# Expert weight stream of the MoE layer: two chunks per transfer, with the ring buffers, their semaphores and the host layout regrouped to match

A Trainium2 kernel in raw Bass, reviewed for correctness before it was run.

## The reference

~~~python
import jax
import jax.numpy as jnp
from jax import lax
import numpy as np
D_MODEL = 1024
BATCH = 1
SEQ = 256
DEPTH = 2
N_META = 16
LEAD = 128
PAD = LEAD - N_META
Q_BLOCK = 128
CHUNK = 64
EPS = 1e-6
NEG_INF = -1e30
MLA_HEADS = 8
MLA_Q_LORA = 256
MLA_KV_LORA = 128
MLA_NOPE = 64
MLA_ROPE = 32
MLA_V = 64
MLA_QK = MLA_NOPE + MLA_ROPE
MLA_VW = MLA_HEADS * MLA_V
ROPE_THETA = 10000.0
GLA_HEADS = 4
GLA_DK = 64
GLA_DV = 128
GLA_KW = GLA_HEADS * GLA_DK
GLA_VW = GLA_HEADS * GLA_DV
GLA_GATE_RANK = 16
GLA_GATE_NORM = 16.0
HGRN_HEADS = 4
HGRN_DK = 128
HGRN_DV = 128
HGRN_KW = HGRN_HEADS * HGRN_DK
HGRN_VW = HGRN_HEADS * HGRN_DV
N_BRANCH = 3
IN_SPLITS = (MLA_Q_LORA, MLA_KV_LORA, MLA_ROPE, GLA_KW, GLA_KW, GLA_VW, GLA_GATE_RANK, GLA_VW, HGRN_KW, HGRN_KW, HGRN_VW, HGRN_VW, N_BRANCH * D_MODEL)
IN_COLS = sum(IN_SPLITS)
D_FF = 2816
N_EXPERTS = 8
TOP_K = 2
D_EXPERT = 3584
MOE_BLOCK = 128
N_DENSE = (DEPTH + 1) // 2
N_MOE = DEPTH // 2
kernel_name = 'hybrid_mla_gla_hgrn2_moe_block'
def rmsnorm(x, g):
    xf = x.astype(jnp.float32)
    y = xf * lax.rsqrt(jnp.mean(xf * xf, axis=-1, keepdims=True) + EPS)
    return (y * g.astype(jnp.float32)).astype(x.dtype)
def rope(x, pos):
    half = x.shape[-1] // 2
    inv = ROPE_THETA ** (-jnp.arange(half, dtype=jnp.float32) / half)
    ang = pos.astype(jnp.float32)[:, None] * inv[None, :]
    cos = jnp.cos(ang)[None, :, None, :]
    sin = jnp.sin(ang)[None, :, None, :]
    xf = x.astype(jnp.float32)
    x1, x2 = xf[..., :half], xf[..., half:]
    return jnp.concatenate([x1 * cos - x2 * sin, x1 * sin + x2 * cos], axis=-1).astype(x.dtype)
def causal_block_attention(q, k, v):
    B, L, H, dq = q.shape
    padw = ((0, 0), (PAD, 0), (0, 0), (0, 0))
    qp, kp, vp = (jnp.pad(t, padw) for t in (q, k, v))
    Lp = L + PAD
    nb = Lp // Q_BLOCK
    key_pos = jnp.arange(Lp)
    key_ok = key_pos >= PAD
    q_blocks = qp.reshape(B, nb, Q_BLOCK, H, dq).transpose(1, 0, 2, 3, 4)
    scale = dq ** -0.5
    def attend(args):
        qb, i = args
        s = jnp.einsum('bqhd,bkhd->bhqk', qb, kp).astype(jnp.float32) * scale
        q_pos = i * Q_BLOCK + jnp.arange(Q_BLOCK)
        mask = (key_pos[None, :] <= q_pos[:, None]) & key_ok[None, :]
        p = jax.nn.softmax(jnp.where(mask, s, NEG_INF), axis=-1).astype(vp.dtype)
        return jnp.einsum('bhqk,bkhd->bqhd', p, vp)
    o = lax.map(attend, (q_blocks, jnp.arange(nb)))
    o = o.transpose(1, 0, 2, 3, 4).reshape(B, Lp, H, v.shape[-1])
    return o[:, PAD:]
def chunk_gated_linear_attention(q, k, v, log_g):
    dtype = v.dtype
    B, L, H, dk = q.shape
    dv = v.shape[-1]
    Lp = L + PAD
    N = Lp // CHUNK
    padw = ((0, 0), (PAD, 0), (0, 0), (0, 0))
    def to_chunks(t):
        return jnp.pad(t.astype(jnp.float32), padw).reshape(B, N, CHUNK, H, t.shape[-1])
    q, k, v, log_g = (to_chunks(t) for t in (q, k, v, log_g))
    b = jnp.cumsum(log_g, axis=2)
    b_ref = b[:, :, CHUNK // 2 - 1:CHUNK // 2]
    b_last = b[:, :, CHUNK - 1:CHUNK]
    causal = jnp.tril(jnp.ones((CHUNK, CHUNK), dtype=bool))
    a = jnp.einsum('bnihd,bnjhd->bnhij', q * jnp.exp(b - b_ref), k * jnp.exp(b_ref - b))
    a = jnp.where(causal, a, 0.0)
    o_intra = jnp.einsum('bnhij,bnjhv->bnihv', a, v)
    d_state = jnp.einsum('bnjhd,bnjhv->bnhdv', k * jnp.exp(b_last - b), v)
    decay = jnp.exp(b_last[:, :, 0])
    def step(S, inp):
        ds_n, dec_n = inp
        return dec_n[..., None] * S + ds_n, S
    _, s_prev = lax.scan(step, jnp.zeros((B, H, dk, dv), jnp.float32),
                         (jnp.moveaxis(d_state, 1, 0), jnp.moveaxis(decay, 1, 0)))
    s_prev = jnp.moveaxis(s_prev, 0, 1)
    o_inter = jnp.einsum('bnihd,bnhdv->bnihv', q * jnp.exp(b), s_prev)
    o = (o_intra + o_inter).reshape(B, Lp, H, dv)[:, PAD:]
    return o.astype(dtype)
def mla_branch(x_dq, x_dkv, x_kr, cq_norm, w_uq, ckv_norm, w_ukv, q_norm, k_norm):
    B, L, _ = x_dq.shape
    pos = jnp.arange(L, dtype=jnp.int32)
    q = (rmsnorm(x_dq, cq_norm) @ w_uq).reshape(B, L, MLA_HEADS, MLA_QK)
    kv = (rmsnorm(x_dkv, ckv_norm) @ w_ukv).reshape(B, L, MLA_HEADS, MLA_NOPE + MLA_V)
    k_rope = jnp.broadcast_to(x_kr[:, :, None, :], (B, L, MLA_HEADS, MLA_ROPE))
    k = jnp.concatenate([kv[..., :MLA_NOPE], k_rope], axis=-1)
    v = kv[..., MLA_NOPE:]
    q = rmsnorm(q, q_norm)
    k = rmsnorm(k, k_norm)
    q = jnp.concatenate([q[..., :MLA_NOPE], rope(q[..., MLA_NOPE:], pos)], axis=-1)
    k = jnp.concatenate([k[..., :MLA_NOPE], rope(k[..., MLA_NOPE:], pos)], axis=-1)
    return causal_block_attention(q, k, v).reshape(B, L, MLA_VW)
def gla_branch(x_q, x_k, x_v, x_gd, x_r, w_g2, b_g, o_norm):
    B, L, _ = x_q.shape
    log_g = jax.nn.log_sigmoid((x_gd @ w_g2 + b_g).astype(jnp.float32)) / GLA_GATE_NORM
    q = x_q.reshape(B, L, GLA_HEADS, GLA_DK) * (GLA_DK ** -0.5)
    k = x_k.reshape(B, L, GLA_HEADS, GLA_DK)
    v = x_v.reshape(B, L, GLA_HEADS, GLA_DV)
    o = chunk_gated_linear_attention(q, k, v, log_g.reshape(B, L, GLA_HEADS, GLA_DK))
    return rmsnorm(o, o_norm).reshape(B, L, GLA_VW) * jax.nn.silu(x_r)
def hgrn2_branch(x_q, x_f, x_i, x_g, lower_bound, o_norm):
    B, L, _ = x_q.shape
    f = lower_bound + (1.0 - lower_bound) * jax.nn.sigmoid(x_f.astype(jnp.float32))
    log_f = jnp.log(f)
    k = 1.0 - f
    q = jax.nn.silu(x_q)
    o = chunk_gated_linear_attention(q.reshape(B, L, HGRN_HEADS, HGRN_DK), k.reshape(B, L, HGRN_HEADS, HGRN_DK),
                                     x_i.reshape(B, L, HGRN_HEADS, HGRN_DV), log_f.reshape(B, L, HGRN_HEADS, HGRN_DK))
    return rmsnorm(o, o_norm).reshape(B, L, HGRN_VW) * jax.nn.silu(x_g)
def swiglu(u, w_gate, w_up, w_down):
    return (jax.nn.silu(u @ w_gate) * (u @ w_up)) @ w_down
def moe_swiglu(u, w_router, b_router, w_gate, w_up, w_down):
    B, L, D = u.shape
    T = B * L
    A = T * TOP_K
    xt = u.reshape(T, D)
    logits = (xt @ w_router + b_router).astype(jnp.float32)
    top_val, top_idx = lax.top_k(logits, TOP_K)
    gate = jax.nn.softmax(top_val, axis=-1)
    e_flat = top_idx.reshape(A)
    tok_flat = jnp.repeat(jnp.arange(T, dtype=jnp.int32), TOP_K)
    order = jnp.argsort(e_flat)
    e_sorted = e_flat[order]
    counts = jnp.bincount(e_flat, length=N_EXPERTS)
    start = jnp.cumsum(counts) - counts
    padded = (counts + MOE_BLOCK - 1) // MOE_BLOCK * MOE_BLOCK
    pend = jnp.cumsum(padded)
    pstart = pend - padded
    dest = pstart[e_sorted] + jnp.arange(A) - start[e_sorted]
    n_blocks = -(-A // MOE_BLOCK) + N_EXPERTS
    P = n_blocks * MOE_BLOCK
    slot_tok = jnp.zeros((P,), jnp.int32).at[dest].set(tok_flat[order])
    slot_w = jnp.zeros((P,), jnp.float32).at[dest].set(gate.reshape(A)[order])
    block_expert = jnp.minimum(jnp.searchsorted(pend, jnp.arange(n_blocks) * MOE_BLOCK, side='right'), N_EXPERTS - 1)
    def expert_block(args):
        tok, e = args
        xb = xt[tok]
        hb = jax.nn.silu(xb @ w_gate[e]) * (xb @ w_up[e])
        return hb @ w_down[e]
    y_slots = lax.map(expert_block, (slot_tok.reshape(n_blocks, MOE_BLOCK), block_expert))
    y_slots = y_slots.reshape(P, D) * slot_w[:, None].astype(u.dtype)
    return jnp.zeros((T, D), u.dtype).at[slot_tok].add(y_slots).reshape(B, L, D)
def setup_inputs(seed: int = 0) -> dict:
    key = jax.random.key(seed)
    keys = iter(jax.random.split(key, 40))
    f32 = jnp.float32
    def w(shape, fan_in):
        return jax.random.normal(next(keys), shape, f32) * (fan_in ** -0.5)
    def gain(shape):
        return 1.0 + 0.02 * jax.random.normal(next(keys), shape, f32)
    def small(shape, s):
        return s * jax.random.normal(next(keys), shape, f32)
    return {
        'x': jax.random.normal(next(keys), (BATCH, SEQ, D_MODEL), f32),
        'meta_tokens': small((N_META, D_MODEL), 1.0),
        'attn_norm': gain((DEPTH, D_MODEL)),
        'w_in': w((DEPTH, D_MODEL, IN_COLS), D_MODEL),
        'mla_cq_norm': gain((DEPTH, MLA_Q_LORA)),
        'w_mla_uq': w((DEPTH, MLA_Q_LORA, MLA_HEADS * MLA_QK), MLA_Q_LORA),
        'mla_ckv_norm': gain((DEPTH, MLA_KV_LORA)),
        'w_mla_ukv': w((DEPTH, MLA_KV_LORA, MLA_HEADS * (MLA_NOPE + MLA_V)), MLA_KV_LORA),
        'mla_q_norm': gain((DEPTH, MLA_QK)),
        'mla_k_norm': gain((DEPTH, MLA_QK)),
        'w_gla_g2': w((DEPTH, GLA_GATE_RANK, GLA_KW), GLA_GATE_RANK),
        'b_gla_g': small((DEPTH, GLA_KW), 0.1),
        'gla_o_norm': gain((DEPTH, GLA_DV)),
        'hgrn_lower_bounds': small((DEPTH, HGRN_KW), 0.1),
        'hgrn_o_norm': gain((DEPTH, HGRN_DV)),
        'w_mla_o': w((DEPTH, MLA_VW, D_MODEL), MLA_VW),
        'w_gla_o': w((DEPTH, GLA_VW, D_MODEL), GLA_VW),
        'w_hgrn_o': w((DEPTH, HGRN_VW, D_MODEL), HGRN_VW),
        'w_out': w((DEPTH, D_MODEL, D_MODEL), D_MODEL),
        'ffn_norm': gain((DEPTH, D_MODEL)),
        'w_ff_gate': w((N_DENSE, D_MODEL, D_FF), D_MODEL),
        'w_ff_up': w((N_DENSE, D_MODEL, D_FF), D_MODEL),
        'w_ff_down': w((N_DENSE, D_FF, D_MODEL), D_FF),
        'w_router': w((N_MOE, D_MODEL, N_EXPERTS), D_MODEL),
        'b_router': small((N_MOE, N_EXPERTS), 0.01),
        'w_exp_gate': w((N_MOE, N_EXPERTS, D_MODEL, D_EXPERT), D_MODEL),
        'w_exp_up': w((N_MOE, N_EXPERTS, D_MODEL, D_EXPERT), D_MODEL),
        'w_exp_down': w((N_MOE, N_EXPERTS, D_EXPERT, D_MODEL), D_EXPERT),
    }
def reference(x, meta_tokens, attn_norm, w_in, mla_cq_norm, w_mla_uq, mla_ckv_norm, w_mla_ukv, mla_q_norm, mla_k_norm,
              w_gla_g2, b_gla_g, gla_o_norm, hgrn_lower_bounds, hgrn_o_norm, w_mla_o, w_gla_o, w_hgrn_o, w_out,
              ffn_norm, w_ff_gate, w_ff_up, w_ff_down, w_router, b_router, w_exp_gate, w_exp_up, w_exp_down):
    B = x.shape[0]
    meta = jnp.broadcast_to(meta_tokens[None].astype(x.dtype), (B, N_META, D_MODEL))
    h = jnp.concatenate([meta, x], axis=1)
    L = h.shape[1]
    lbs = jax.nn.softmax(hgrn_lower_bounds.astype(jnp.float32), axis=0)
    lbs = jnp.cumsum(lbs, axis=0) - lbs[0]
    offsets = np.cumsum(IN_SPLITS)[:-1]
    for layer in range(DEPTH):
        u = rmsnorm(h, attn_norm[layer])
        (mla_dq, mla_dkv, mla_kr, gla_q, gla_k, gla_v, gla_gd, gla_r,
         hgrn_q, hgrn_f, hgrn_i, hgrn_g, gate_logits) = jnp.split(u @ w_in[layer], offsets, axis=-1)
        o_mla = mla_branch(mla_dq, mla_dkv, mla_kr, mla_cq_norm[layer], w_mla_uq[layer], mla_ckv_norm[layer],
                           w_mla_ukv[layer], mla_q_norm[layer], mla_k_norm[layer])
        o_gla = gla_branch(gla_q, gla_k, gla_v, gla_gd, gla_r, w_gla_g2[layer], b_gla_g[layer], gla_o_norm[layer])
        o_hgrn = hgrn2_branch(hgrn_q, hgrn_f, hgrn_i, hgrn_g, lbs[layer], hgrn_o_norm[layer])
        gates = jax.nn.sigmoid(gate_logits).reshape(B, L, N_BRANCH, D_MODEL)
        mixed = (gates[:, :, 0] * (o_mla @ w_mla_o[layer])
                 + gates[:, :, 1] * (o_gla @ w_gla_o[layer])
                 + gates[:, :, 2] * (o_hgrn @ w_hgrn_o[layer]))
        h = h + mixed @ w_out[layer]
        u = rmsnorm(h, ffn_norm[layer])
        if layer % 2 == 0:
            i = layer // 2
            h = h + swiglu(u, w_ff_gate[i], w_ff_up[i], w_ff_down[i])
        else:
            i = layer // 2
            h = h + moe_swiglu(u, w_router[i], b_router[i], w_exp_gate[i], w_exp_up[i], w_exp_down[i])
    return h[:, N_META:]
_drawn_inputs = setup_inputs
def setup_inputs(seed=0):
    import zlib
    import numpy as np
    out = dict(_drawn_inputs(seed))
    spreads = {}
    factors = {'mla_cq_norm': 8.0,
     'mla_ckv_norm': 4.665,
     'mla_q_norm': 6.479,
     'mla_k_norm': 8.0,
     'hgrn_lower_bounds': 16.973,
     'hgrn_o_norm': 3.103,
     'gla_o_norm': 3.77,
     'b_router': 23.187}
    for name, (base, spread) in spreads.items():
        noise = np.random.default_rng([zlib.crc32(name.encode()), seed]).standard_normal(out[name].shape)
        drawn = base * np.exp(spread * noise) if base else spread * noise
        out[name] = jnp.asarray(drawn.astype(out[name].dtype))
    for name, factor in factors.items():
        out[name] = (out[name] * factor).astype(out[name].dtype)
    return out
~~~

## The kernel before

This version passed the check below.

Parts that the change does not touch are left out, as marked.

~~~python
from contextlib import ExitStack
import concourse.bass as bass
import numpy as np
from concourse import mybir
F32, F32R, I32 = mybir.dt.float32, mybir.dt.float32r, mybir.dt.int32
ALU = mybir.AluOpType
ACT = mybir.ActivationFunctionType
AX = mybir.AxisListType
P = 128
D = 1024
KD = D // P
META = 16
SEQ = 256
T = META + SEQ
DEPTH = 2
EPS = 1e-6
NEG = -1e30
GUARD = 40.0
HEADS, NOPE, ROPE, VDIM = 8, 64, 32, 64
QK = NOPE + ROPE
CH = 64
NCH = 5
LP = NCH * CH
OFF = CH - META
GLA_DK = 64
FF = 2816
NF = FF // P
NE = 8
DE = 3584
SWAP = np.roll(np.arange(ROPE), ROPE // 2)
COL = dict(dq=0, dkv=256, kr=384, gq=416, gk=672, gv=928, gd=1440, r=1456,
           hq=1968, hf=2480, hi=2992, hg=3504, gate=4016)
BLOCKS = ((0, META), (META, P), (META + P, P))
RAW, HI, LOOK, LOOK_LO = 6, 4, 3, 2
MRAW = 14
AHEAD = 2
ROWS = 32
N_T = 3
HALVES = (2, 3)
CAPS = tuple(ROWS * n for n in HALVES)
CAP = ROWS * N_T
PAIR_CAP = sum(CAPS)
FIRST_T = (0, HALVES[0])
TILES = sum(HALVES)
NQ = P // ROWS
MAX_PAIRS = 8
DQ = D // NQ
STRIPS = ((0, 1024), (1024, 1024), (2048, 1024), (3072, 512))
WIDE = STRIPS[:-1]
BOTH = 2
HALF_P = P // 2
N_DN = DE // P // 2
def expert_order():
    order, ends = [], []
    for s in range(len(WIDE)):
        for which in range(2):
            order += [(s, which, kt) for kt in range(0, KD, 2)]
            ends.append(len(order) - 1)
    order += [(len(WIDE), BOTH, kt) for kt in range(0, KD, 2)]
    ends += [len(order) - 1] * 2
    return order, ends[0::2], ends[1::2]
GATE_UP, GATE_END, UP_END = expert_order()
GU = len(GATE_UP)
ITEM = GU + N_DN
PAIR = 2 * ITEM
SCATTER_AT = 2
GATHER_AT = 12
TURNED_AT = 16
LOOP_SLOT = 16
MORE = (-1, 64, 128, 192, 1e9), (0, 64, 96, 160, 224)
FEW = (1, 1, 1, 1, 0), (1, -1, 1, 1, 1)
MANY = (0, 0, 0, 0, 0), (0, 1, 0, 0, 0)
STEPS = len(FEW[0])
# ... lines 74 to 86 left out
PCOL = {}
# ... lines 88 to 94 left out
NPAR = param_columns()
# ... lines 96 to 128 left out
def dense_tile(a, layer, kind, i):
# ... lines 130 to 139 left out
    else:
        w = np.asarray(a["w_in"][layer])
        if kind == "gd":
# ... lines 143 to 145 left out
            tile[:, QK:P] = w[:, COL["kr"] + SWAP]
            return tile.reshape(r, P, c).transpose(1, 0, 2).reshape(P, r * c)
        if kind == "v":
            c0 = COL["gv"] + i * P if i < 4 else COL["hi"] + (i - 4) * P
# ... lines 150 to 153 left out
        w = w[:, c0:c0 + P]
    return np.asarray(w).reshape(r, P, c).transpose(1, 0, 2).reshape(P, r * c)
def mla_steps(layer):
    out = [("ss", 0), ("vm", 0)]
# ... lines 158 to 162 left out
def la_steps(layer, unit):
# ... lines 164 to 170 left out
    late = vt + 3 + (unit == 0)
    at += [("kt", 0, late), ("kt", 1, late + 1), ("ds", 0, late + 2), ("ds", 1, late + 3)]
    head = late + 5
    for h in range(0, 4 if unit == 0 else 2, 2):
# ... lines 175 to 178 left out
LATE = dict(ss=(0, 1), vm=(1, 0), qk=(0, 1), nrm=(0, 1), sc=(2, 1), rc=(1, 0), pt=(1, 1), pv=(0, 1),
            gz=(0, 1), scan=(1, 0), mul1=(0, 1), mul2=(1, 0), mul3=(0, 1), vt=(0, 0), kt=(0, 0), o=(0, 1), n=(0, 0))
def build_schedule():
    jobs = []
    side = {}
    for layer in range(DEPTH):
# ... lines 185 to 194 left out
        for n, (_, s, i) in enumerate(heads):
            if s == "nrm" and i % 2 == 0:
                slot = at + n * (end - at) // len(heads)
                side[slot].insert(side[slot].index((layer, s, i)) + 1, (layer, "ks", i))
        for s in mla[len(heads):]:
            side.setdefault(end + s[2] // 2, []).append(s)
# ... lines 201 to 203 left out
        if layer % 2 == 0:
            jobs += ff_jobs(layer)
    order = [(slot, s) for slot in sorted(side) for s in side[slot]]
    shares = dict(pe={}, act={}, dve={})
    for slot, s in order:
        for engine, late in zip(shares, (0, *LATE.get(s[1], (0, 0)))):
            shares[engine].setdefault(slot + late, []).append(s)
    return jobs, shares
def bass_hybrid_trunk(nc, A, out):
    jobs, shares = build_schedule()
    NG = len(jobs)
# ... lines 215 to 230 left out
    PE_PART = {"ss", "vm", "qk", "nrm", "sc", "pt", "pv", "gz", "vt", "kt", "ds", "a", "o", "n"}
    ACT_PART = {"ss", "vm", "qk", "nrm", "sc", "rc", "pt", "ot", "gz", "pre", "scan", "mul1", "mul2", "vt", "kt",
                "o"}
    DVE_PART = {"ss", "qk", "ks", "nrm", "sc", "rc", "pt", "pv", "ot", "gz", "scan", "mul1", "mul2", "mul3", "kt",
                "ds", "a", "o", "n"}
    number = {}
    count = dict(mla=[0, 0, 0], la=[0, 0, 0])
    MLA_NAMES = {"ss", "vm", "qk", "ks", "nrm", "sc", "rc", "pt", "pv", "ot"}
    for e, (engine, have) in enumerate(zip(shares, (PE_PART, ACT_PART, DVE_PART))):
        for slot in sorted(shares[engine]):
            for s in shares[engine][slot]:
                c = count["mla" if s[1] in MLA_NAMES else "la"]
                c[e] += takes(have, s)
# ... lines 244 to 246 left out
    ORDER = {1: 0, 2: 1, 0: 2}
# ... lines 248 to 251 left out
    with ExitStack() as ctx:
        def sb(name, shape, dt=F32, c=ctx):
            return c.enter_context(nc.sbuf_tensor(name, shape, dt))
        def sem(name):
            return ctx.enter_context(nc.semaphore(name))
        bank = [ctx.enter_context(nc.psum_tensor(f"bank{i}", [P, 512], F32)) for i in range(8)]
# ... lines 258 to 260 left out
        C = sb("C", [P, A["consts"].shape[1]])
# ... lines 262 to 283 left out
        UH = sb("UH", [P, KD, T], F32R, mix)
        UL = sb("UL", [P, KD, T], F32R, mix)
        ez = sb("ez", [P, 2, T], c=mix)
        tok = ExitStack()
        OH = sb("OH", [P, 4, T], F32R, tok)
        OL = sb("OL", [P, 4, T], F32R, tok)
        Q, K, G, B, X, QE, KE = (sb(n, [P, 2, LP], c=tok) for n in ("Q", "K", "G", "B", "X", "QE", "KE"))
# ... lines 291 to 293 left out
        VT = sb("VT", [P, 4, T], c=tok)
        V = sb("V", [P, 2, 512], c=tok)
        V0 = sb("V0", [P, 512], c=tok)
        KLT = sb("KLT", [P, 4, 256], c=tok)
        S = sb("S", [P, 4, 4, P], c=tok)
        AT = sb("AT", [P, 2, 3 * P], c=tok)
        AT_RT = sb("AT_RT", [P, 2, T], c=tok)
# ... lines 301 to 303 left out
        O = sb("O", [P, 2, 4, T], c=tok)
# ... lines 305 to 321 left out
        OT = sb("OT", [P, 4, T], c=tok)
        tok.close()
        dense = ExitStack()
        HH = sb("HH", [P, NF, T], F32R, dense)
        HL = sb("HL", [P, NF, T], F32R, dense)
        XH = sb("XH", [P, KD, T], F32R, dense)
        XL = sb("XL", [P, KD, T], F32R, dense)
        dense.close()
        mix.close()
        turned_hs = sb("turned_hs", [P, DE * CAP // P])
        xt = sb("xt", [P, TILES, KD, ROWS])
        utok = sb("utok", [P, 2, D])
        acc = sb("acc", [P, 2, D])
        sg = sb("sg", [P, N_T * DQ])
        hs = sb("hs", [P, N_T * DQ])
        ysb = sb("ysb", [P, TILES, DQ])
        turned_w = sb("turned_w", [P, TILES, SEQ])
        both_w = sb("both_w", [P, TILES, 2, SEQ])
        token_slots = sb("token_slots", [P, P, 2, 2, 2])
        sel = [sb(f"sel{h}", [P, 2, c]) for h, c in enumerate(CAPS)]
        sel_one = sb("sel_one", [P, 2, CAP])
        rt = sb("rt", [P, 20, 2, NE])
        ranks = sb("ranks", [P, 3 * NE])
        over, halves = sb("over", [P, 2, STEPS, NE]), sb("halves", [P, 4, 16])
        plan = sb("plan", [P, 16])
        slot, top = sb("slot", [P, 2, 2]), sb("top", [P, 2, 4])
        slot_w = sb("slot_w", [P, 2, 2, 2])
        row_of = sb("row_of", [P, 8])
        row_r = sb("row_r", [P, 2])
        iit = sb("iit", [1, 16 * 16])
        item_f = sb("item_f", [1, 4, 16])
        it_i = sb("it_i", [1, 16], I32)
        nit_i = sb("nit_i", [1, 2], I32)
        late = sb("late", [P, 192])
        chunk = [sb(f"chunk{i}", [P, 2048]) for i in range(MRAW)]
        MC = sb("MC", [P, A["moe_consts"].shape[1]])
        mc = {}
        at = 0
        for name, n in MOE_CONSTS:
            mc[name] = MC[:, at:at + n]
            at += n
        iota, tri = mc["iota"], mc["tri"]
        slot_rows = nc.dram_tensor("slot_rows", (P, 8), F32, kind="Internal").ap()
        landed = [sem(f"landed{i}") for i in range(RAW)]
        x_landed = [sem(f"x_landed{i}") for i in range(KD // 2)]
        zero_made, pair_added = sem("zero_made"), sem("pair_added")
        ones_landed, const_landed, par_landed, small_landed = (
            sem("ones_landed"), sem("const_landed"), sem("par_landed"), sem("small_landed"))
        small_used = sem("small_used")
        zeroed, sq_added = sem("zeroed"), sem("sq_added")
        hi_made, lo_made = sem("hi_made"), sem("lo_made")
        stream_done = sem("stream_done")
        bank_free = [sem("bank0_free"), sem("bank1_free")]
        norm_sq, norm_sum, norm_r, u_ready = sem("norm_sq"), sem("norm_sum"), sem("norm_r"), sem("u_ready")
        logit_read, exp_made, silu_done = sem("logit_read"), sem("exp_made"), sem("silu_done")
        mix_done, mixed_hi = sem("mix_done"), sem("mixed_hi")
        x_hi, x_ready = sem("x_hi"), sem("x_ready")
        fg_silu = sem("fg_silu")
        f_sig, gate_made = sem("f_sig"), sem("gate_made")
        kr_read, kr_made = sem("kr_read"), sem("kr_made")
        f_ready, lb_exp, lb_sub, lb_ready = sem("f_ready"), sem("lb_exp"), sem("lb_sub"), sem("lb_ready")
        mla_psum, mla_act, mla_dve = sem("mla_psum"), sem("mla_act"), sem("mla_dve")
        la_psum, la_act, la_dve = sem("la_psum"), sem("la_act"), sem("la_dve")
        act_step, dve_step = sem("act_step"), sem("dve_step")
        mlanded = [sem(f"mlanded{i}") for i in range(MRAW)]
        router_landed = sem("router_landed")
        moe_const, turned_u, turned_h = sem("moe_const"), sem("turned_u"), sem("turned_h")
        u_whole, u_hi, u_split = sem("u_whole"), sem("u_hi"), sem("u_split")
        utok_made, acc_loaded = sem("utok_made"), sem("acc_loaded")
        logits_ready, router_diff, router_exp = sem("logits_ready"), sem("router_diff"), sem("router_exp")
        chosen, ranked, items_ready = sem("chosen"), sem("ranked"), sem("items_ready")
        count_ready, ranks_read = sem("count_ready"), sem("ranks_read")
        w_made, slots_made, slots_stored, slots_landed = (
            sem("w_made"), sem("slots_made"), sem("slots_stored"), sem("slots_landed"))
        sel_made, sel_moved, sel_begun = sem("sel_made"), sem("sel_moved"), sem("sel_begun")
        turned_w_made, row_moved, both_made = sem("turned_w_made"), sem("row_moved"), sem("both_made")
        scattered, added, last_scattered, last_added = (
            sem("scattered"), sem("added"), sem("last_scattered"), sem("last_added"))
        x_gathered, x_front, x_back = sem("x_gathered"), sem("x_front"), sem("x_back")
        chunk_done, sg_made, h_made, h_turned = sem("chunk_done"), sem("sg_made"), sem("h_made"), sem("h_turned")
        y_made = sem("y_made")
        out_stored = sem("out_stored")
        class Steps:
            def __init__(self, eng, s):
                self.eng, self.s, self.n = eng, s, 0
            def __call__(self, ins):
                ins.then_inc(self.s, 1)
                self.n += 1
            def wait(self):
                self.eng.wait_ge(self.s, self.n)
        def drained(eng, o):
            eng.wait_ge(bank_free[o % 2], o // 2 + 1)
        def tile_source(layer, kind, i):
            r, c = tile_shape(kind, i)
            return A["w_dense"][place[(layer, kind, i)], :, 0:r * c].rearrange("p (r c) -> p r c", r=r), (r, c)
        def expert_chunk(e, k):
            return A["w_exp"][bass.ds(e, 1), k, :, :].rearrange("o p c -> (o p) c")
        last_out = of_job[-1]["out"]
        norm_before = {g for g, (_, k, i) in enumerate(jobs) if g and i == 0 and k in ("dq", "fg")}
        norm_after = {n + 1: of_job[g]["out"] - KD for n, g in enumerate(sorted(norm_before))}
        norm_after[len(norm_before) + 1] = last_out + 1 - KD
        squares_at = {}
        phase = 0
        for g, (_, kind, i) in enumerate(jobs):
            if kind == "wout" or kind == "fd" and i % 3 == 2:
                m = i if kind == "wout" else i // 3
                phase += m == 0
                if m < KD - 1:
                    squares_at[g + 1] = (phase, m)
        def squares_of_act(phase, m):
            return KD * phase - KD // 2 + m + 1 if phase else m // 2 + 1
        need_u = {g: n for n, g in enumerate(g for g, (_, k, i) in enumerate(jobs)
                                             if i == 0 and k in ("dq", "wout"))}
        whole_before = {0: 0, 2: 1, 3: 2}
        ff_start = {g for g, (_, k, i) in enumerate(jobs) if i == 0 and k == "fg"}
        block = ctx.enter_context(nc.Block())
        @block.sync
        def _(sp):
            def load_chunk(e, k):
                sp.dma_start(chunk[k % MRAW][:], expert_chunk(e, k)).then_inc(mlanded[k % MRAW], 16)
            def first_chunks(g):
                last_wo = J(DEPTH - 1, "wo", 3)
                if g == NG - AHEAD - 1:
                    sp.wait_ge(stream_done, last_wo["part"] + last_wo["parts"])
                    sp.wait_ge(mix_done, 16 * DEPTH)
                    sp.dma_start(MC[:], A["moe_consts"]).then_inc(moe_const, 16)
                if NG - AHEAD - 1 <= g < NG - 1:
                    load_chunk(0, g - (NG - AHEAD - 1))
            for n in range(KD // 2):
                sp.dma_start(hT[:, 2 * n:2 * n + 2, :], A["tokens"][:, 2 * n:2 * n + 2, :]).then_inc(x_landed[n], 16)
            sp.dma_start(par[:], A["params"]).then_inc(par_landed, 16)
            for g, (layer, kind, i) in enumerate(jobs):
                if g == 2:
                    sp.dma_start(C[:, 2 * P:], A["consts"][:, 2 * P:]).then_inc(const_landed, 16)
                if layer == DEPTH - 1 and kind == "r" and i == 0:
                    sp.dma_start(wr[:], A["w_router"][0].rearrange("(k p) e -> p k e", p=P)).then_inc(router_landed, 16)
                    sp.dma_start(brb[:], A["b_router"][0:1, :].broadcast_to([P, NE])).then_inc(router_landed, 16)
                if kind == "gk" and i == 0:
                    if layer:
                        drained(sp, J(layer, "dq", 0)["out"] - 1)
                        drained(sp, J(layer, "dq", 0)["out"] - 2)
                    sp.dma_start(wuq[:], A["w_uq"][layer]).then_inc(small_landed, 16)
                    sp.dma_start(wukv[:], A["w_ukv"][layer]).then_inc(small_landed, 16)
                    sp.dma_start(wg2[:], A["w_gla_g2"][layer]).then_inc(small_landed, 16)
                if g >= RAW:
                    sp.wait_ge(stream_done, of_job[g - RAW]["part"] + of_job[g - RAW]["parts"])
                src, (r, c) = tile_source(layer, kind, i)
                sp.dma_start(raw[g % RAW][:, 0:r * c].rearrange("p (r c) -> p r c", r=r), src).then_inc(landed[g % RAW], 16)
                first_chunks(g)
            for k in range(AHEAD, MRAW):
                load_chunk(0, k)
            for k in range(MRAW, ITEM):
                sp.wait_ge(chunk_done, k - MRAW + 1)
                load_chunk(0, k)
            sp.wait_ge(items_ready, 1)
            sp.wait_ge(count_ready, 2)
            n_before = sp.value_load(nit_i[0:1, 1:2], min_val=0, max_val=MAX_PAIRS - 1)
            with nc.Fori(0, n_before, engines=bass.OrderedEngineSet([sp.engine]), hint_back_edge=True) as i:
                e = sp.value_load(it_i[0:1, bass.ds(i * 2 + 1, 1)], min_val=0, max_val=NE - 1)
                for k in range(ITEM):
                    sp.wait_ge(chunk_done, i * PAIR + (ITEM + k - MRAW + 1))
                    load_chunk(e, k)
                e = sp.value_load(it_i[0:1, bass.ds(i * 2 + 2, 1)], min_val=0, max_val=NE - 1)
                for k in range(ITEM):
                    sp.wait_ge(chunk_done, i * PAIR + (PAIR + k - MRAW + 1))
                    load_chunk(e, k)
            e = sp.value_load(it_i[0:1, bass.ds(n_before * 2 + 1, 1)], min_val=0, max_val=NE - 1)
            for k in range(ITEM):
                sp.wait_ge(chunk_done, n_before * PAIR + (ITEM + k - MRAW + 1))
                load_chunk(e, k)
            for b in range(2):
                sp.wait_ge(last_added, b + 1)
                sp.dma_start(out[0, b * P:(b + 1) * P, :], acc[:, b, :]).then_inc(out_stored, 16)
            sp.wait_ge(out_stored, 32)
        @block.gpsimd
        def _(pool):
            for g, (layer, kind, i) in enumerate(jobs):
                if g in squares_at and squares_at[g][1]:
                    phase, m = squares_at[g]
                    pool.wait_ge(norm_sq, squares_of_act(phase, m))
                    if m > 1:
                        pool.wait_ge(sq_added, (KD - 2) * (phase - 1) + m - 1)
                    pool.tensor_tensor(gt[:, 0, :], gt[:, 0, :], gt[:, m, :], ALU.add).then_inc(sq_added, 1)
                if kind == "wo" and ORDER[i // 4] == 1:
                    for half in range(2):
                        b, m = i // 4, 2 * (i % 4) + half
                        o = J(layer, kind, i)["out"] + half
                        drained(pool, o)
                        drained(pool, J(layer, "wo", 4 + i % 4)["out"] + half)
                        c = live(layer, kind)
                        pool.tensor_tensor(mixed[:, m, c], mixed[:, m, c], gate_of(b, m)[:, c], ALU.add).then_inc(mix_done, 1)
            pool.wait_ge(norm_r, len(norm_before) + 2)
            pool.memset(ysb[:], 0.0).then_inc(y_made, 1)
            pool.memset(turned_w[:], 0.0).then_inc(turned_w_made, 1)
            pool.wait_ge(slots_made, 1)
            pool.wait_ge(w_made, 1)
# ... lines 518 to 523 left out
        def _(act):
            st = Steps(act, act_step)
            A_ = nc.scalar.activation
# ... lines 527 to 667 left out
            def la(unit, name, i):
                scale = 1.0 / 16 if unit % 3 == 0 else 1.0
                layer = unit // 3
                L = bank[6 + i % 2]
# ... lines 672 to 728 left out
            phase = 1
            for g in range(NG):
                if g + LOOK < NG:
                    split_hi(g + LOOK)
                if g in norm_before:
# ... lines 734 to 779 left out
            act.preload_act_table_set("silu_and_others")
            with nc.Fori(0, n_pairs, engines=bass.OrderedEngineSet([act.engine]), hint_back_edge=True) as i:
                for h, tiles in enumerate(HALVES):
                    t0 = FIRST_T[h]
                    for k in range(ITEM):
                        if h == 0 and k in (GATHER_AT, GU):
                            n = int(k == GU)
# ... lines 787 to 790 left out
                        if k in GATE_END:
                            s_ = GATE_END.index(k)
                            n, p0 = (HALF_P, HALF_P) if s_ == len(WIDE) else (P, 0)
                            act.wait_ge(chunk_done, i * PAIR + (h * ITEM + k + 1))
                            act.wait_ge(h_made, i * (2 * len(STRIPS)) + (h * len(STRIPS) + s_ + 1))
                            ins = A_(sg[p0:P, 0:2 * DQ], bank[0][0:n, 0:2 * DQ], ACT.Silu)
                            if tiles == 3:
                                ins = A_(sg[p0:P, 2 * DQ:3 * DQ], bank[1][0:n, 0:DQ], ACT.Silu)
                            ins.then_inc(sg_made, 1)
                        if k == ITEM - 1:
                            act.wait_ge(chunk_done, i * PAIR + (h * ITEM + ITEM))
                            act.wait_ge(scattered, i + 1)
                            for t in range(tiles):
# ... lines 804 to 806 left out
        def _(dve):
            st = Steps(dve, dve_step)
            E = nc.vector
            TT, TS, STT, CP = E.tensor_tensor, E.tensor_scalar, E.scalar_tensor_tensor, E.tensor_copy
# ... lines 811 to 1040 left out
            def la(unit, name, i):
                layer, u = divmod(unit, 3)
                L = bank[6 + i % 2]
# ... lines 1044 to 1081 left out
                elif name == "kt":
# ... lines 1083 to 1087 left out
                    else:
                        CP(KLT[0:CH, 3, :], L[0:CH, 0:256]).then_inc(la_dve, 1)
                elif name == "ds":
                    dve.wait_ge(la_psum, N(unit, name, i, "pe"))
                    where = [(2 * i, 0, 64), (2 * i + 1, 64, 128)] if u == 0 else [(i, 0, 128)]
# ... lines 1093 to 1167 left out
            phase = 1
            for g in range(NG):
                if g in ff_start:
                    raw_lo(KD - 1)
                if g + LOOK_LO < NG:
                    split_lo(g + LOOK_LO)
                if g in norm_before:
# ... lines 1175 to 1190 left out
            R = lambda n: rt[:, n, :, :]
# ... lines 1192 to 1308 left out
            st.wait()
            TS(slot[:], slot_w[:, 0, :, :], 0.0, None, ALU.add).then_inc(slots_made, 1)
            dve.wait_ge(router_exp, 1)
            st(TS(top[:, :, 3], top[:, :, 2], 1.0, None, ALU.add))
# ... lines 1313 to 1321 left out
            n_pairs = dve.value_load(nit_i[0:1, 0:1], min_val=1, max_val=MAX_PAIRS)
            with nc.Fori(0, n_pairs, engines=bass.OrderedEngineSet([dve.engine]), hint_back_edge=True) as i:
                for h, tiles in enumerate(HALVES):
                    for k in range(ITEM):
                        if h == 0 and k == SCATTER_AT:
                            dve.wait_ge(x_gathered, i * 4 + 2)
                            for n in range(2):
                                TS(slot[:], slot[:], float(-CAPS[n]), None, ALU.add).then_inc(sel_moved, 1)
                                dve.wait_ge(sel_moved, i * 2 + (n + 1))
                                w = CAPS[1 - n]
                                for b in range(2):
                                    ins = TS(sel_one[:, b, 0:w], iota[:, 0:w], slot[:, 0, b:b + 1], None, ALU.is_equal)
                                ins.then_inc(sel_begun, 1)
                                dve.wait_ge(sel_begun, i * 2 + (n + 1))
                                for b in range(2):
                                    ins = STT(sel[1 - n][:, b, :], iota[:, 0:w], slot[:, 1, b:b + 1], sel_one[:, b, 0:w],
                                              ALU.is_equal, ALU.add)
                                ins.then_inc(sel_made, 1)
# ... lines 1340 to 1365 left out
                        if k in UP_END:
# ... lines 1367 to 1369 left out
                            dve.wait_ge(sg_made, i * done + (h * len(STRIPS) + s_ + 2))
                            dve.wait_ge(chunk_done, i * PAIR + (h * ITEM + k + 1))
                            dve.wait_ge(h_turned, i * done + (h * len(STRIPS) + s_ + 1))
                            if s_ < len(WIDE):
# ... lines 1374 to 1396 left out
        def _(pe):
            MM, TR = pe.matmul, pe.transpose
# ... lines 1399 to 1460 left out
            def mla(layer, name, i):
# ... lines 1462 to 1488 left out
                elif name == "nrm":
# ... lines 1490 to 1492 left out
                    M = Ma if p else Mb
# ... lines 1494 to 1517 left out
                elif name == "pv":
                    pe.wait_ge(mla_act, N(layer, "pt", i, "act"))
                    pe.wait_ge(mla_dve, N(layer, "pt", i, "dve"))
                    for b, (lo_, keys) in enumerate(((asks(layer), ptm), (META, ptf), (META + P, ptf))):
                        for q in range(2):
                            c = slice((i - 1 + q) * VDIM, (i + q) * VDIM)
                            w_ = (slice(asks(layer), T), slice(0, 256), slice(256, 384))[b]
                            ins = MM(bank[2][VDIM * q:VDIM * q + VDIM, lo_:T], vtok[:, b, c], keys[:, q, w_],
                                     start=b == 0, stop=b == 2)
                    ins.then_inc(mla_psum, 1)
            def la(unit, name, i):
                layer, u = divmod(unit, 3)
                L = bank[6 + i % 2]
# ... lines 1531 to 1554 left out
                elif name == "kt":
# ... lines 1556 to 1561 left out
                    ins.then_inc(la_psum, 1)
                elif name == "ds":
                    if u == 1:
                        pe.wait_ge(la_act, N(unit, "kt", 1, "act"))
# ... lines 1566 to 1576 left out
                elif name == "a":
                    if i < 2:
                        pe.wait_ge(la_dve, N(unit, "ds", 1, "dve"))
                    else:
                        pe.wait_ge(la_dve, N(unit, "n", i - 2, "dve"))
# ... lines 1582 to 1626 left out
            phase = 1
            for g in range(NG):
                if g in norm_before and g not in ff_start:
                    norm(phase)
                    phase += 1
                for half in range(2):
# ... lines 1633 to 1636 left out
                    for s in shares["pe"].get(2 * g + half, ()):
                        if s[1] in PE_PART:
                            (mla if s[1] in MLA_NAMES else la)(*s)
                if NG - 6 <= g < NG - 2:
                    if g == NG - 6:
                        pe.wait_ge(router_landed, 32)
                    logits(g - NG + 6)
            pe.wait_ge(sq_added, (KD - 2) * phase)
            for b in range(2):
# ... lines 1646 to 1696 left out
            pe.wait_ge(acc_loaded, 4)
            pe.wait_ge(count_ready, 2)
            n_pairs = pe.value_load(nit_i[0:1, 0:1], min_val=1, max_val=MAX_PAIRS)
            with nc.Fori(0, n_pairs, engines=bass.OrderedEngineSet([pe.engine]), hint_back_edge=True,
                         head_slot={pe.engine: LOOP_SLOT}) as i:
                for h, tiles in enumerate(HALVES):
                    done = 2 * len(STRIPS)
                    for k in range(ITEM):
                        kk = h * ITEM + k
                        if h == 0 and k == SCATTER_AT:
                            pe.wait_ge(turned_w_made, i + 1)
                            pe.wait_ge(y_made, i * 2 + 1)
                            pe.wait_ge(x_back, i * 2 + 1)
                            for b in range(2):
                                ins = scatter(4, b, range(TILES))
                            ins.then_inc(scattered, 1)
                        if h == 0 and k in (GATHER_AT, GU):
                            n = int(k == GU)
                            pe.wait_ge(sel_made, i * 2 + (n + 2))
                            if n == 0:
                                pe.wait_ge(added, i + 2)
                            else:
                                pe.wait_ge(x_front, i * 2 + 2)
                                pe.wait_ge(x_back, i * 2 + 2)
                            gather(6, 1 - n)
                        if h == 1 and k == GU:
                            pe.wait_ge(y_made, i * 2 + 2)
                        pe.wait_ge(mlanded[k % MRAW], i * (PAIR // MRAW * 16) + (kk // MRAW + 1) * 16)
                        w_ = chunk[k % MRAW]
                        if k < GU:
                            s_, which, kt0 = GATE_UP[k]
                            b_ = 2 if which == 1 else 0
                            if k == 0:
                                pe.wait_ge(x_front, i * 2 + (h + 1))
                                pe.wait_ge(h_made, i * done + (h * len(STRIPS) + 1))
                            if k == 2:
                                pe.wait_ge(x_back, i * 2 + (h + 1))
                            if kt0 == 0:
                                pe.wait_ge(h_made if which == 1 else sg_made, i * done + (h * len(STRIPS) + s_ + 1))
                            for r in range(2):
                                for t in range(tiles):
                                    for q in range(NQ):
                                        ins = MM(bank[b_ + t // 2][q * ROWS:(q + 1) * ROWS, t % 2 * DQ:(t % 2 + 1) * DQ],
                                                 xt[:, FIRST_T[h] + t, kt0 + r, :],
                                                 w_[:, (r * NQ + q) * DQ:(r * NQ + q + 1) * DQ],
                                                 start=kt0 + r == 0 and t % 2 == 0, stop=kt0 + r == KD - 1,
                                                 skip_group_check=t < 2)
                        else:
                            d = k - GU
                            for r in range(2):
                                f = 2 * d + r
                                s_, j = h_block(f)
                                if j == 0:
                                    pe.wait_ge(h_turned, i * done + (h * len(STRIPS) + s_ + 2))
                                for t in range(tiles):
                                    at = turned_at(s_, t, j, tiles)
                                    for q in range(NQ):
                                        ins = MM(bank[4 + t // 2][q * ROWS:(q + 1) * ROWS, t % 2 * DQ:(t % 2 + 1) * DQ],
                                                 turned_hs[:, at:at + ROWS],
                                                 w_[:, (r * NQ + q) * DQ:(r * NQ + q + 1) * DQ],
                                                 start=f == 0 and t % 2 == 0, stop=f == DE // P - 1,
                                                 skip_group_check=t < 2)
                        ins.then_inc(chunk_done, 1)
            pe.wait_ge(turned_w_made, n_pairs + 1)
            pe.wait_ge(x_front, n_pairs * 2 + 1)
# ... lines 1762 to 1766 left out
CONSTS = [("ident", P), ("ones", P), ("cos", T), ("smask", 432), ("cmask", P),
          ("reset", LP), ("pair", P)]
MOE_CONSTS = [("iota", P), ("tri", P), ("more", STEPS * NE), ("sizes", 2 * STEPS * NE), ("twice", NE),
              ("items", NE), ("rows", 8)]
def constants():
# ... lines 1772 to 1782 left out
    j, i = np.arange(CH)[:, None], np.arange(CH)[None, :]
    c["cmask"][0:CH, 0:CH] = j <= i
    c["cmask"][CH:P, CH:P] = j <= i
    c["pair"][:] = p[:, None] // NOPE == p[None, :] // NOPE
    c["reset"][:] = (np.arange(LP) % CH != 0)[None, :]
    out = np.concatenate([c[n] for n, _ in CONSTS], 1).astype(np.float32)
    first = np.arange(NE) > 0
    table = lambda rows: np.tile(np.stack([np.asarray(r, np.float32)[first.astype(int)] for r in zip(*rows)]).reshape(1, -1),
                                 (P, 1))
    m = dict(iota=np.tile(p[None, :], (P, 1)), tri=p[:, None] < p[None, :], more=table(MORE),
             sizes=np.concatenate([table(FEW), table(MANY)], 1), twice=np.tile(2 * np.arange(NE)[None, :], (P, 1)),
             items=np.tile(np.arange(NE)[None, :], (P, 1)), rows=np.zeros((P, 8)))
    m["rows"][:, 0:TILES] = p[:, None] % ROWS + ROWS * np.arange(TILES)[None, :] - PAIR_CAP
    moe = np.concatenate([m[n] for n, _ in MOE_CONSTS], 1).astype(np.float32)
    return out, moe
WEIGHTS = ["w_gla_g2", "w_router", "b_router"]
def expert_chunks(a):
    out = np.empty((NE, ITEM, P, 2048), np.float32)
    of_h = np.concatenate([hidden_row(b) for b in range(DE // P)])
    gu = [np.asarray(a[n])[0].reshape(NE, KD, P, DE) for n in ("w_exp_gate", "w_exp_up")]
    for k, (s, which, kt) in enumerate(GATE_UP):
        c0, w = STRIPS[s]
        for n, m in enumerate((0, 1) if which == BOTH else (which,)):
            part = gu[m][:, kt:kt + 2, :, c0:c0 + w].transpose(0, 2, 1, 3)
            out[:, k].reshape(NE, P, 2, 1024)[:, :, :, n * w:(n + 1) * w] = part
    dn = np.asarray(a["w_exp_down"])[0][:, of_h].reshape(NE, N_DN, 2, P, D)
    out[:, GU:] = dn.transpose(0, 1, 3, 2, 4).reshape(NE, N_DN, P, 2048)
    return out
def lay_out(a):
    ins = {n: np.ascontiguousarray(a[n]) for n in WEIGHTS + []}
    tokens = np.concatenate([np.asarray(a["meta_tokens"]), np.asarray(a["x"])[0]], 0)
    ins["tokens"] = np.ascontiguousarray(tokens.T.reshape(KD, P, T).transpose(1, 0, 2))
    par = np.zeros((P, DEPTH, NPAR), np.float32)
    src = dict(attn="attn_norm", ffn="ffn_norm", cq="mla_cq_norm", ckv="mla_ckv_norm", qn="mla_q_norm",
               kn="mla_k_norm", bg="b_gla_g", glao="gla_o_norm", hgrno="hgrn_o_norm", lb="hgrn_lower_bounds")
    for name, key in src.items():
        v = np.asarray(a[key])
        for layer in range(DEPTH):
            rows = min(P, v.shape[1])
            cols = v[layer].reshape(-1, rows).T
            if name in ("qn", "kn"):
                par[rows:P, layer, PCOL[name]] = cols[NOPE + SWAP, 0]
            par[0:rows, layer, PCOL[name]:PCOL[name] + cols.shape[1]] = cols
    ins["w_exp"] = expert_chunks(a)
    uq = np.asarray(a["w_mla_uq"]).reshape(DEPTH, 2, P, HEADS, QK)
    uq = np.concatenate([uq, uq[..., NOPE + SWAP]], 4).transpose(0, 2, 1, 3, 4)
    ukv = np.asarray(a["w_mla_ukv"]).reshape(DEPTH, P, HEADS, NOPE + VDIM)
    ins["w_ukv"] = np.concatenate([ukv[..., h].reshape(DEPTH, P, -1) for h in (slice(0, NOPE), slice(NOPE, None))], 2)
    ins["w_uq"] = np.ascontiguousarray(uq.reshape(DEPTH, P, 2, HEADS * P))
    jobs = build_schedule()[0]
    ins["w_dense"] = np.zeros((len(jobs), P, KD * P), np.float32)
    for g, (layer, kind, i) in enumerate(jobs):
        tile = dense_tile(a, layer, kind, i)
        ins["w_dense"][g, :, 0:tile.shape[1]] = tile
    ins["params"] = par
    ins["consts"], ins["moe_consts"] = constants()
    return ins
def kernel(**inputs):
# ... lines 1841 to 1844 left out
    A = {n[3:]: nc.dram_tensor(n, a.shape, mybir.dt.from_np(a.dtype), kind="ExternalInput").ap()
         for n, a in arrays.items()}
    out = nc.dram_tensor("out", (1, SEQ, D), F32, kind="ExternalOutput").ap()
# ... lines 1848 to 1850 left out
~~~

## The change

The expert weights used to arrive as 1 MiB chunks in a ring of fourteen buffers, one transfer and one semaphore per chunk. This version packs two consecutive chunks side by side in DRAM and brings them in with one 2 MiB transfer into a ring of seven double-width buffers. The tensor engine still consumes single chunks, now as halves of a buffer, and waits for a landing only on even chunks. The aim is half as many transfers and waits with the same SBUF footprint and prefetch depth.

~~~diff
--- before.py
+++ after.py
@@ -32,8 +32,10 @@
            hq=1968, hf=2480, hi=2992, hg=3504, gate=4016)
 BLOCKS = ((0, META), (META, P), (META + P, P))
 RAW, HI, LOOK, LOOK_LO = 6, 4, 3, 2
 MRAW = 14
+TWO = 2
+SLOTS = MRAW // TWO
 AHEAD = 2
 ROWS = 32
 N_T = 3
 HALVES = (2, 3)
@@ -352,9 +354,9 @@
         item_f = sb("item_f", [1, 4, 16])
         it_i = sb("it_i", [1, 16], I32)
         nit_i = sb("nit_i", [1, 2], I32)
         late = sb("late", [P, 192])
-        chunk = [sb(f"chunk{i}", [P, 2048]) for i in range(MRAW)]
+        chunk = [sb(f"chunk{i}", [P, TWO * 2048]) for i in range(SLOTS)]
         MC = sb("MC", [P, A["moe_consts"].shape[1]])
         mc = {}
         at = 0
         for name, n in MOE_CONSTS:
@@ -382,9 +384,9 @@
         f_ready, lb_exp, lb_sub, lb_ready = sem("f_ready"), sem("lb_exp"), sem("lb_sub"), sem("lb_ready")
         mla_psum, mla_act, mla_dve = sem("mla_psum"), sem("mla_act"), sem("mla_dve")
         la_psum, la_act, la_dve = sem("la_psum"), sem("la_act"), sem("la_dve")
         act_step, dve_step = sem("act_step"), sem("dve_step")
-        mlanded = [sem(f"mlanded{i}") for i in range(MRAW)]
+        mlanded = [sem(f"mlanded{i}") for i in range(SLOTS)]
         router_landed = sem("router_landed")
         moe_const, turned_u, turned_h = sem("moe_const"), sem("turned_u"), sem("turned_h")
         u_whole, u_hi, u_split = sem("u_whole"), sem("u_hi"), sem("u_split")
         utok_made, acc_loaded = sem("utok_made"), sem("acc_loaded")
@@ -414,9 +416,9 @@
         def tile_source(layer, kind, i):
             r, c = tile_shape(kind, i)
             return A["w_dense"][place[(layer, kind, i)], :, 0:r * c].rearrange("p (r c) -> p r c", r=r), (r, c)
         def expert_chunk(e, k):
-            return A["w_exp"][bass.ds(e, 1), k, :, :].rearrange("o p c -> (o p) c")
+            return A["w_exp"][bass.ds(e, 1), k // TWO, :, :].rearrange("o p c -> (o p) c")
         last_out = of_job[-1]["out"]
         norm_before = {g for g, (_, k, i) in enumerate(jobs) if g and i == 0 and k in ("dq", "fg")}
         norm_after = {n + 1: of_job[g]["out"] - KD for n, g in enumerate(sorted(norm_before))}
         norm_after[len(norm_before) + 1] = last_out + 1 - KD
@@ -437,17 +439,18 @@
         block = ctx.enter_context(nc.Block())
         @block.sync
         def _(sp):
             def load_chunk(e, k):
-                sp.dma_start(chunk[k % MRAW][:], expert_chunk(e, k)).then_inc(mlanded[k % MRAW], 16)
+                slot = k // TWO % SLOTS
+                sp.dma_start(chunk[slot][:], expert_chunk(e, k)).then_inc(mlanded[slot], 16)
             def first_chunks(g):
                 last_wo = J(DEPTH - 1, "wo", 3)
                 if g == NG - AHEAD - 1:
                     sp.wait_ge(stream_done, last_wo["part"] + last_wo["parts"])
                     sp.wait_ge(mix_done, 16 * DEPTH)
                     sp.dma_start(MC[:], A["moe_consts"]).then_inc(moe_const, 16)
                 if NG - AHEAD - 1 <= g < NG - 1:
-                    load_chunk(0, g - (NG - AHEAD - 1))
+                    load_chunk(0, TWO * (g - (NG - AHEAD - 1)))
             for n in range(KD // 2):
                 sp.dma_start(hT[:, 2 * n:2 * n + 2, :], A["tokens"][:, 2 * n:2 * n + 2, :]).then_inc(x_landed[n], 16)
             sp.dma_start(par[:], A["params"]).then_inc(par_landed, 16)
             for g, (layer, kind, i) in enumerate(jobs):
@@ -467,28 +470,28 @@
                     sp.wait_ge(stream_done, of_job[g - RAW]["part"] + of_job[g - RAW]["parts"])
                 src, (r, c) = tile_source(layer, kind, i)
                 sp.dma_start(raw[g % RAW][:, 0:r * c].rearrange("p (r c) -> p r c", r=r), src).then_inc(landed[g % RAW], 16)
                 first_chunks(g)
-            for k in range(AHEAD, MRAW):
+            for k in range(TWO * AHEAD, MRAW, TWO):
                 load_chunk(0, k)
-            for k in range(MRAW, ITEM):
-                sp.wait_ge(chunk_done, k - MRAW + 1)
+            for k in range(MRAW, ITEM, TWO):
+                sp.wait_ge(chunk_done, k - MRAW + TWO)
                 load_chunk(0, k)
             sp.wait_ge(items_ready, 1)
             sp.wait_ge(count_ready, 2)
             n_before = sp.value_load(nit_i[0:1, 1:2], min_val=0, max_val=MAX_PAIRS - 1)
             with nc.Fori(0, n_before, engines=bass.OrderedEngineSet([sp.engine]), hint_back_edge=True) as i:
                 e = sp.value_load(it_i[0:1, bass.ds(i * 2 + 1, 1)], min_val=0, max_val=NE - 1)
-                for k in range(ITEM):
-                    sp.wait_ge(chunk_done, i * PAIR + (ITEM + k - MRAW + 1))
+                for k in range(0, ITEM, TWO):
+                    sp.wait_ge(chunk_done, i * PAIR + (ITEM + k - MRAW + TWO))
                     load_chunk(e, k)
                 e = sp.value_load(it_i[0:1, bass.ds(i * 2 + 2, 1)], min_val=0, max_val=NE - 1)
-                for k in range(ITEM):
-                    sp.wait_ge(chunk_done, i * PAIR + (PAIR + k - MRAW + 1))
+                for k in range(0, ITEM, TWO):
+                    sp.wait_ge(chunk_done, i * PAIR + (PAIR + k - MRAW + TWO))
                     load_chunk(e, k)
             e = sp.value_load(it_i[0:1, bass.ds(n_before * 2 + 1, 1)], min_val=0, max_val=NE - 1)
-            for k in range(ITEM):
-                sp.wait_ge(chunk_done, n_before * PAIR + (ITEM + k - MRAW + 1))
+            for k in range(0, ITEM, TWO):
+                sp.wait_ge(chunk_done, n_before * PAIR + (ITEM + k - MRAW + TWO))
                 load_chunk(e, k)
             for b in range(2):
                 sp.wait_ge(last_added, b + 1)
                 sp.dma_start(out[0, b * P:(b + 1) * P, :], acc[:, b, :]).then_inc(out_stored, 16)
@@ -1720,10 +1723,11 @@
                                 pe.wait_ge(x_back, i * 2 + 2)
                             gather(6, 1 - n)
                         if h == 1 and k == GU:
                             pe.wait_ge(y_made, i * 2 + 2)
-                        pe.wait_ge(mlanded[k % MRAW], i * (PAIR // MRAW * 16) + (kk // MRAW + 1) * 16)
-                        w_ = chunk[k % MRAW]
+                        if k % TWO == 0:
+                            pe.wait_ge(mlanded[k // TWO % SLOTS], i * (PAIR // MRAW * 16) + (kk // MRAW + 1) * 16)
+                        w_ = chunk[k // TWO % SLOTS][:, k % TWO * 2048:(k % TWO + 1) * 2048]
                         if k < GU:
                             s_, which, kt0 = GATE_UP[k]
                             b_ = 2 if which == 1 else 0
                             if k == 0:
@@ -1806,9 +1810,10 @@
             part = gu[m][:, kt:kt + 2, :, c0:c0 + w].transpose(0, 2, 1, 3)
             out[:, k].reshape(NE, P, 2, 1024)[:, :, :, n * w:(n + 1) * w] = part
     dn = np.asarray(a["w_exp_down"])[0][:, of_h].reshape(NE, N_DN, 2, P, D)
     out[:, GU:] = dn.transpose(0, 1, 3, 2, 4).reshape(NE, N_DN, P, 2048)
-    return out
+    return np.ascontiguousarray(out.reshape(NE, ITEM // TWO, TWO, P, 2048).transpose(0, 1, 3, 2, 4)).reshape(
+        NE, ITEM // TWO, P, TWO * 2048)
 def lay_out(a):
     ins = {n: np.ascontiguousarray(a[n]) for n in WEIGHTS + []}
     tokens = np.concatenate([np.asarray(a["meta_tokens"]), np.asarray(a["x"])[0]], 0)
     ins["tokens"] = np.ascontiguousarray(tokens.T.reshape(KD, P, T).transpose(1, 0, 2))
~~~

## The check

The check is the build for the chip, then a run in the instruction-level simulator with its race detector on. The run must end, and the outputs must be finite and agree with the reference within bounds. The ways it can end:

A. it passes
B. a data race: two accesses to the same memory (SBUF, PSUM or DRAM) that nothing orders, a PSUM bank conflict among them
C. a semaphore race: a wait that different increments can meet, or an increment or clear that is not ordered with a wait and can change what the wait sees
D. deadlock or hang: instructions wait on each other for ever, whether the build finds the cycle, the simulator stops, or the run times out
E. NaN or inf turns up in an output or on the way
F. wrong values: finite, but they differ from the reference by more than the check allows
G. a read of memory that was never written or still holds another tile's data, or an access out of bounds
H. the build refuses the kernel: no space, an operand or instruction that the hardware rules do not allow, or a check of the builder such as low-precision accumulation
I. the chip stops the program with an error

## The review, before the run

**Constants.** `GU` is 3·2·4 + 4 = 28 and `N_DN` is 14, so `ITEM` = 42 and `PAIR` = 84. An item is 21 transfers, and 21 is three turns of `SLOTS` = 7. Every item therefore starts at slot 0, and no transfer straddles two items or two experts.

**Landing counts.** A slot receives three loads per item and six per pair, 96 increments. PE waits for `i * (PAIR // MRAW * 16) + (kk // MRAW + 1) * 16`, where `PAIR // MRAW` is 6. The load number within an item is `(k//2)//7`, which equals `k//14`. For h=1, `kk//14` is 3 + `k//14`. Odd chunks rely on the wait made one chunk earlier on the same engine, and that transfer's full 16 covers both halves.

**Buffer reuse.** Loading k, k+1 overwrites k-14 and k-13, so `chunk_done` must reach k-12. `k - MRAW + TWO` is exactly that. Keeping the old `+ 1` would have freed the slot one chunk early. All three later forms carry `+ TWO`, with bases `ITEM`, `PAIR` and `n_before * PAIR + ITEM`. PE has waited for a slot's landing before it raises that `chunk_done`, so only one transfer is in flight per `mlanded` semaphore. PE is the only engine seen to raise `chunk_done`.

**Prologue.** `first_chunks` loads k = 0 and 2, then `range(TWO * AHEAD, MRAW, TWO)` loads 4 to 12. The seven slots are each filled once. `range(MRAW, ITEM, TWO)` ends at k=40.

**Deadlock.** The last load of the first item waits for 28, as before. The next item's first load waits for 30. PE can reach 42 with what is already loaded, so no cycle forms.

**Layout.** The host reshapes to (NE, 21, 2, P, 2048), swaps the P and pair axes, and flattens. Row p is then the even chunk followed by the odd one. `w_` takes `k % TWO * 2048` onward, which matches. Re-slicing an access pattern is already done with `iota[:, 0:w]`. Rows are 16 KiB over 128 partitions, and an expert's stride in elements is unchanged.

**Space.** Seven buffers of 16 KiB per partition equal fourteen of 8 KiB. `MC` keeps its place, and seven semaphores fewer are used.

**Least trusted place: the early loads.** The buffers reuse memory of the closed `tok` and `dense` stacks. `AHEAD` still counts transfers, so the early footprint doubles.
- The bytes of old chunk 1 are now written at job NG-3 instead of NG-2. Old chunks 2 and 3 are written at NG-2 instead of after the last job's load.
- At NG-3, SP waits for `stream_done` of the last `wo` and for `mix_done` at `16 * DEPTH`.
- Those waits cover the `tok` buffers. PE's last `wo` follows the ACT and DVE work feeding `OH`/`OL`, and `mix_done` closes the gate products and adds.
- `UH`/`UL` stay live through `wout`. In the old kernel chunks 2 to 13 were loaded with no wait for the later `wout` jobs, so `UH`/`UL` cannot lie under that range, nor under chunks 0 and 1.
- The buffers allocated from `turned_hs` to `late` add up to about 69 KB per partition. The chunks start above that, while `UH`, `UL` and `ez` take about 19.6 KB after earlier `mix` storage. The added early bytes thus fall on `tok` buffers or free space.
- The remaining danger is a buffer read after `mix_done` but before the first `wout` finishes, such as `mixed`, lying exactly under old chunk 1. Its allocation is not shown. Old chunks 2 and 3 are still protected by `stream_done` of the first `wout`.

**Numerics.** Matmul order, start/stop flags, banks and operands are unchanged. Dropping odd landing waits removes no other ordering, because the banks are guarded by semaphores of their own, such as `sg_made`, `h_made`, `added` and `y_made`.

Chances: A 0.88, B 0.05, C 0.01, D 0.015, E 0.005, F 0.015, G 0.01, H 0.01, I 0.005.

Forecast: A

## The result

The version passed the check. It also gave the right result on a Trainium2 chip.

## Which parts matter

Each of these was run through the same check:

- the change without its part at lines 356 to 386 (from `chunk = [sb(f"chunk{i}", [P, 2048]) for i in range(MRAW)]`) of the kernel before: was refused by the build ("AssertionError: in_.size() = 524288, out.size() = 262144 in_.shape = (128, 4096), out.shape = (128, 2048) /   line 440, in bass_hybrid_trunk: @block.sync /   line 473, in _: first_chunks(g)")
- the change without its part at lines 418 to 441 (from `return A["w_exp"][bass.ds(e, 1), k, :, :].rearrange("o p c -> (o p) c"`) of the kernel before: was refused by the build ("IndexError: list index out of range /   line 1852, in kernel: bass_hybrid_trunk(nc, A, out) /   line 440, in bass_hybrid_trunk: @block.sync")
- the change without its part at lines 471 to 490 (from `for k in range(AHEAD, MRAW):`) of the kernel before: failed with a data race ("RaceCondition: Single-core race (core 0) / WRITE(chunk1) without proper synchronization with prior op WRITE(chunk1) that updates mlanded1 to 16, but this WRITE only waited on mlanded1 >= 0. Both are SDMA packets (numbered per (queue, engine) ring, over the whole run, in the order their producers registered them): prior is packets on HWDGE queue of SP (qSPDynamicHW) engines 0,1,2,3,4,5,6,7,8,9,10,11,12,13,14,15 (#235 on engine 0); current is packets on HWDGE queue of SP (qSPDynamicHW) engines 0,1,2,3,4,5,6,7,8,9,10,11,12,13,14,15 (#237 on engine 0): same ")

## Why

The version holds because the buffers, their semaphores, the transfer index, the load loops, PE's indexing and the host layout all moved together to a unit of two chunks.

**Grid.** `GU` is 28 and `N_DN` is 14, so `ITEM` is 42, or 21 transfers, which is three turns of seven slots. Each item starts at slot 0, and no transfer spans two experts. An odd chunk count per item would not split into pairs, and the host's reshape to `ITEM // TWO` pairs would fail. A transfer count that seven does not divide would have broken the landing counts and the release distance, because `k // TWO % SLOTS` restarts at slot 0 in each item.

**One transfer in flight per slot.** `first_chunks` issues `load_chunk(0, TWO * (g - (NG - AHEAD - 1)))`, so k = 0 and k = 2 go to slots 0 and 1. `for k in range(TWO * AHEAD, MRAW, TWO)` then starts at k = 4, slot 2. With the old loops left in place, `range(AHEAD, MRAW)` begins at k = 2 and loads slot 1, which `first_chunks` has already loaded, with no wait for that load's landing between. The race detector reported that: "WRITE(chunk1) without proper synchronization with prior op WRITE(chunk1) that updates mlanded1 to 16". The start of that loop is therefore necessary. By reading so is the step, since k = 4 and k = 5 would both load slot 2 (not run alone).

**Release of a slot.** Loading k and k+1 replaces chunks k-14 and k-13. SP waits for `k - MRAW + TWO` increments of `chunk_done`, plus the chunks of the items before, which means PE has finished both halves. The old `+ 1` would free the slot while PE may still read the second half. The run without that hunk also carried `+ 1`, but it stopped at the earlier double load, so `+ TWO` has not been tried alone (not run).

**Landing.** A slot receives 48 increments per item and 96 per pair. PE waits for `i * (PAIR // MRAW * 16) + (kk // MRAW + 1) * 16`, and `PAIR // MRAW * 16` is 96. The wait under `if k % TWO == 0:` asks for the transfer's full 16, so the odd chunk that follows on the same engine is covered. The Trainium skill's page "DMA: Bandwidth & Descriptors" says only the full count means that all the data has landed, and warns against two transfers in flight on one semaphore. Here PE's `chunk_done` follows its landing wait, so the next load on a slot comes after the previous one has landed.

**Shapes and indices.** Leaving the old `chunk` and `mlanded` lists made the DMA sizes differ, 524288 against 262144, and the build refused it. Leaving the old `expert_chunk` and `load_chunk` gave "list index out of range": `chunk[k % MRAW]` goes past the seven buffers, at k = 8 in the new loop.

**Layout.** The host transposes to (NE, 21, P, 2, 2048), so row p holds the even chunk and then the odd one. PE reads from `k % TWO * 2048`. Omitting the transpose would keep the element count while mixing partitions and chunks, which by reading would show as wrong values (not run).

**Early loads.** Old chunk 1's bytes are now written at job NG-3 instead of NG-2, and old chunks 2 and 3 at NG-2. The race detector accepted this. The full SBUF map and the last readers of the reused bytes are in lines left out above, so the margin is not settled. Whether the larger transfers save time is not shown either.

## On a chip

This version also gave the right result on a Trainium2 chip. A simulator pass alone leaves open how the 16 DMA engines of a transfer actually finish, which the DMA page describes as independent; the code covers that by waiting for full multiples of 16 with one transfer per slot in flight. Nothing shown measures the effect on speed.

## The review in hindsight

The forecast was right. The step that decided it was the count of the whole ring: 21 transfers as three turns of seven slots, `k - MRAW + TWO` for release, and 96 increments per pair for landing. The prologue line, "The seven slots are each filled once", named the very property that breaks when the old loops are kept, as the `chunk1` race shows.

Picking the early loads as the least trusted place was sound, because they are the one point where timing moved against buffers that share memory. The review argued from the old kernel's passing run and from sizes (about 69 KB up to `late`). It said openly that the allocation of `mixed` is not shown. The passing run closes that doubt for this check without showing which wait does the work.

One point was thin: the layout paragraph and PE's slice rest on reading alone, and no run with a part left out isolates them.

## What to carry to other kernels

When transfers in a ring are made larger, recount in the new unit everything that was counted in the old one: the number of buffers and semaphores, the prefetch prologue's start and step, the release count, the source index, and the consumer's index and landing wait. Here the build refused the kernel when the buffers and semaphores, or the source index with its slot, were left behind, and leaving the load loops behind was a race; the release count and the consumer's side were not tried alone. Check that each slot has only one transfer in flight on its semaphore, and that the consumer waits for the full multiple of 16. A prefetch depth counted in transfers reaches more bytes earlier, so look again at what else uses that memory.
